# A change to a kernel

A Trainium2 kernel in raw Bass. Each change is traced through the code before it is run; then its result is given, and at the end why.

## The inputs

From the reference program:

~~~python
D_MODEL = 2048
BATCH = 1
SEQ = 256
DEPTH = 2
BRANCH_W = D_MODEL // 2
N_BRANCH = 4
CHUNK = 64
EPS = 1e-6
GDN_HEADS = 8
GDN_DK = BRANCH_W // GDN_HEADS
GDN_CONV = 4
GDN_QKV = 3 * BRANCH_W
HGRN_HEADS = 8
HGRN_DK = BRANCH_W // HGRN_HEADS
S5_GROUP = 16
S5_GROUPS = BRANCH_W // S5_GROUP
S5_STATE = 64
RET_HEADS = 8
RET_DK = BRANCH_W // RET_HEADS
ROPE_BASE = 10000.0
MAX_START = 4096
GATE_COLS = N_BRANCH * D_MODEL
SPLIT_SIZES = (GDN_QKV, GDN_HEADS, GDN_HEADS, BRANCH_W,
               BRANCH_W, BRANCH_W, BRANCH_W, BRANCH_W,
               BRANCH_W, BRANCH_W,
               BRANCH_W, BRANCH_W, BRANCH_W, BRANCH_W,
               GATE_COLS)
N_IN = sum(SPLIT_SIZES)
kernel_name = 'hybrid_gdn_hgrn2_s5_retention_gated_merge'
~~~

The reference program's inputs, by name, type and shape:

~~~text
x: float32 [1, 256, 2048]
positions: int32 [1, 256]
norm_w: float32 [2, 2048]
w_in: float32 [2, 2048, 22544]
gdn_conv_w: float32 [2, 3072, 4]
gdn_a_log: float32 [2, 8]
gdn_dt_bias: float32 [2, 8]
gdn_norm_w: float32 [2, 128]
hgrn_lb_logits: float32 [2, 1024]
hgrn_norm_w: float32 [2, 128]
s5_lambda_re: float32 [2, 64, 64]
s5_lambda_im: float32 [2, 64, 64]
s5_log_dt: float32 [2, 64]
s5_b_re: float32 [2, 64, 64, 16]
s5_b_im: float32 [2, 64, 64, 16]
s5_c_re: float32 [2, 64, 16, 64]
s5_c_im: float32 [2, 64, 16, 64]
s5_d: float32 [2, 1024]
s5_glu_w: float32 [2, 1024, 1024]
s5_glu_b: float32 [2, 1024]
w_branch: float32 [2, 4, 1024, 2048]
w_out: float32 [2, 2048, 2048]
final_norm_w: float32 [2048]
~~~

## The kernel

This version passes the check below. Parts that the changes do not touch are left out, as marked.

~~~python
import math
from contextlib import ExitStack
import numpy as np
import concourse.bass as bass
from concourse import mybir
P = 128
D_MODEL, SEQ, DEPTH = 2048, 256, 2
BRANCH_W = D_MODEL // 2
UNITS = BRANCH_W // P
KT = D_MODEL // P
KB = BRANCH_W // P
EPS = 1e-6
# ... lines 13 to 16 left out
ST = 4
STATE_TILES = ST * UNITS
# ... lines 19 to 30 left out
NB = len(BLOCKS)
# ... lines 32 to 68 left out
GA_N, GB_N, HA_N, RA_N, SA_N = 20, 4, 11, 5, 4
# ... lines 70 to 72 left out
def shape_constants():
# ... lines 74 to 97 left out
    for part, s in ((0, 1.0), (1, -1.0)):
        cmask[:, part, 0] = s * even[:, None]
        cmask[:, part, 1] = s * (1 - even)[:, None]
# ... lines 101 to 107 left out
def trunk_kernel(nc, A, out):
# ... lines 109 to 111 left out
    ctx = ExitStack()
    with ctx:
        def sb(name, shape, dt=f32):
            return ctx.enter_context(nc.sbuf_tensor(name, shape, dt))
        def bank(name):
            return ctx.enter_context(nc.psum_tensor(name, [P, 512], f32))
        def sem(name):
            return ctx.enter_context(nc.semaphore(name))
        with ExitStack() as again:
            y_parts_a, y_parts_b, y_parts_c = (
                again.enter_context(nc.sbuf_tensor(name, shape, f32r)) for name, shape in (
# ... lines 123 to 133 left out
        s5_view = region[:, :].rearrange("p (a t n) -> p a t n", a=6, t=ST)
# ... lines 135 to 141 left out
        ident, upto, neg_upto, after, mask_dt, mask_ds = (sq[:, a, :] for a in range(6))
# ... lines 143 to 172 left out
        s5_par = sb("s5_par", [P, 4, STATE_ROWS + ST])
# ... lines 174 to 206 left out
        h_w = h_att1 = xm[1][:, 1, :]
        h_ms = sb("h_ms", [P, 4])
        junk, h_o = (hsig[:, n, :].rearrange("p (a n) -> p a n", a=2) for n in range(2))
        g_o, r_o = xm
        rx = [sb(f"rx{n}", [P, SEQ]) for n in range(2)]
        rsw = [mix[:, 3, :], sb("rsw1", [P, SEQ])[:, :]]
        rv = sb("rv", [P, 2, P])
        r_att = sb("r_att", [P, 3, P])
        r_st = sb("r_st", [P, 2, 6])
        r_mv = sb("r_mv", [P, 2, 2])
        r_rs = sb("r_rs", [P, 2])
        s_u = in_work(SEQ)
        b_raw = sb("b_raw", [P, 2, ST, S5_GROUP])
        c_raw = sb("c_raw", [P, 2, S5_STATE])
        b_t = sb("b_t", [P, 4, ST, S5_GROUP])
        bc_pad = sb("bc_pad", [P, 4, P])
        bc_T = sb("bc_T", [P, 4, P])
        glu_s = [conv_in[n][:, CONV - 1:] for n in range(2)]
        abT = rx[1][0:2 * UNITS, :]
        assert work_at[0] == 2 * UNITS * SEQ
        rope_at, rope_n, rms = (v.rearrange("p a n -> p (a n)") for v in (rr, vb, vn))
        def in_turn(first, second, s):
            return bass.AP(first.tensor, first.offset, [list(first.ap[0]), [2 * s, P // (2 * s)],
                                                        [second.offset - first.offset + s, 2], [1, s]])
        def blocks_of(v, s):
            return v.rearrange("p (b two s) -> p b two s", two=2, s=s)
        def halves_of(first, second, s):
            return bass.AP(first.tensor, first.offset, [list(first.ap[0]), [second.offset - first.offset, 2],
                                                        [2 * s, P // (2 * s)], [1, s]])
        def y_parts(c):
            hi = (y_parts_b[:, 0], y_parts_b[:, 1], y_parts_a[:, 2],
                  y_parts_c[:, 4096:6144].rearrange("p (u n) -> p u n", u=UNITS))[c]
            return hi, y_parts_a[:, N_BRANCH if c == 2 else c]
# ... lines 240 to 248 stand in the diff
        turn_banks = (SB, HA, GA, GB)
        out_banks = ((PJ[0], PJ[1]), (SA, RA))
        squares_in, consts_in, x_in, pos_in, x_out = (
            sem("squares_in"), sem("consts_in"), sem("x_in"), sem("pos_in"), sem("x_out"))
        s5_in, s5_act, s5_dve = sem("s5_in"), sem("s5_act"), sem("s5_dve")
        vec_in, ab_in, params_in, params_used = sem("vec_in"), sem("ab_in"), sem("params_in"), sem("params_used")
        raw_full = [sem(f"raw_full{s}") for s in range(RING)]
        raw_used = [sem(f"raw_used{s}") for s in range(RING)]
        hi_ready, split_used = sem("hi_ready"), sem("split_used")
        high_negated, low_landed = sem("high_negated"), sem("low_landed")
        h_hi_ready = sem("h_hi_ready")
        y_hi_ready, y_lo_ready = sem("y_hi_ready"), sem("y_lo_ready")
        ret_in = sem("ret_in")
        bc_in, bc_used, bc_padded = sem("bc_in"), sem("bc_used"), sem("bc_padded")
        vec_rowsT, vec_ready = sem("vec_rowsT"), sem("vec_ready")
        s5_rows_ready, s5_rowsT, s5_par_ready = sem("s5_rows_ready"), sem("s5_rowsT"), sem("s5_par_ready")
        x_scaled, x_half, x_summed, x_weighed, final_ready, final_act, final_w_in = (
            sem("x_scaled"), sem("x_half"), sem("x_summed"), sem("x_weighed"), sem("final_ready"), sem("final_act"),
            sem("final_w_in"))
        diag_ready, sq_ready, ms_ready, rms_ready, h_ready = (
            sem("diag_ready"), sem("sq_ready"), sem("ms_ready"), sem("rms_ready"), sem("h_ready"))
        turned, turn_hi, turn_lo = sem("turned"), sem("turn_hi"), sem("turn_lo")
        ab_hi, ab_split, ab_staged, ab_projected = (
            sem("ab_hi"), sem("ab_split"), sem("ab_staged"), sem("ab_projected"))
        ab_written, ab_ready, act_p, dve_p = sem("ab_written"), sem("ab_ready"), sem("act_p"), sem("dve_p")
        g_ready, gc_written, cols_ready = sem("g_ready"), sem("gc_written"), sem("cols_ready")
        pj_read = sem("pj_read")
        ga_w, ga_r = sem("ga_written"), sem("ga_read")
        gb_w, gb_r = sem("gb_written"), sem("gb_read")
        ha_w, ha_r = sem("ha_written"), sem("ha_read")
        ra_w, ra_r = sem("ra_written"), sem("ra_read")
        sa_w, sa_r = sem("sa_written"), sem("sa_read")
        spread_ready, dec_raised, dec_masked = sem("spread_ready"), sem("dec_raised"), sem("dec_masked")
# ... lines 282 to 291 left out
        u_staged, s5_used = sem("u_staged"), sem("s5_used")
# ... lines 293 to 306 left out
        block = ctx.enter_context(nc.Block())
        @block.sync
        def _(sp):
# ... lines 310 to 353 left out
            for c, ready in ((2, final_ready), (0, final_act), (3, final_ready), (1, final_act)):
                sp.wait_ge(ready, 1 if c in (2, 0) else 2)
                n = slice(c * WIDE, (c + 1) * WIDE)
# ... lines 357 to 359 left out
        def _(pool):
            pool.sem_inc(pj_read, 2)
            pool.sem_inc(split_used, RING)
            for s in raw_used + [ga_r, gb_r, ha_r, ra_r, sa_r, gdn_qkv_used, hgrn_used, ret_used, s5_used,
                                 bc_used, params_used]:
                pool.sem_inc(s, 1)
            def s5_matrices(n):
                l, u = n // UNITS, n % UNITS
                n1 = n + 1
                pool.wait_ge(bc_used, n1)
                for a, name in enumerate(("s5_b_re", "s5_b_im")):
                    for j in range(ST):
                        pool.dma_start(b_raw[:, a, j, :], A[name][ds(l, 1), ds(u * (2 * ST) + 2 * j, 2), :, :]
                                       .rearrange("l g p c -> (l g p) c")).then_inc(bc_in, 16)
                for a, name in enumerate(("s5_c_re", "s5_c_im")):
                    pool.dma_start(c_raw[:, a, :], A[name][ds(l, 1), ds(u * (2 * ST), 2 * ST), :, :].rearrange(
                        "l g c p -> (l g c) p")).then_inc(bc_in, 16)
                pool.wait_ge(bc_in, n1 * (16 * (2 * ST + 2)))
                pool.wait_ge(s5_par_ready, 1)
                scale = [s5_par[:, 2 + a, ds(n * ST, ST)].unsqueeze(2).to_broadcast([P, ST, S5_GROUP])
# ... lines 380 to 388 left out
                bview = bc_pad[:, 0:2, :].rearrange("p n (j g c) -> p n j g c", j=ST, g=2)
                for g in range(2):
                    rows_g = slice(64 * g, 64 * g + 64)
# ... lines 392 to 460 left out
        def _(act):
# ... lines 462 to 480 left out
            for l in range(DEPTH):
# ... lines 482 to 505 left out
                def phases(n):
                    for j in range(ST):
                        A_(s5_re[:, j, :], steps[:, :], ACT.Copy, scale=s5_par[:, 1, n * ST + j:n * ST + j + 1])
# ... lines 509 to 519 left out
                def gate_logits():
                    act.wait_ge(ab_projected, l1)
                    A_(abT, RA[0:2 * UNITS, 0:SEQ], ACT.Copy).then_inc(ab_staged, 1)
# ... lines 523 to 543 left out
                for u in range(UNITS):
# ... lines 545 to 547 left out
                    ga0, gb0 = n * GA_N, n * GB_N
                    ha0, sa0, cv0 = n * HA_N, n * SA_N, n * 3
# ... lines 550 to 559 left out
                    def decays_t():
                        act.wait_ge(gb_w, gb0 + 1)
                        A_(dec_t[:, 0:3:2, :], GB[:, 0:2 * P].rearrange("p (a n) -> p a n", a=2), ACT.Exp).then_inc(dec_raised, 1)
                        A_(dec_t[:, 1, :], GB[:, 2 * P:3 * P], ACT.Exp, bias=unit_cols[:, u, C_SUF0:C_SUF0 + 1]).then_inc(gb_r, 1)
                    def decays_s():
                        act.wait_ge(gb_w, gb0 + 2)
                        A_(dec_s[:, :, :], GB[:, 0:2 * P].rearrange("p (a n) -> p a n", a=2), ACT.Exp).then_inc(gb_r, 1)
# ... lines 567 to 570 left out
                    def tap(m, k):
                        part = (1, 0, 2)[m]
                        return conv_w[:, ds(u + part * UNITS, 1), k:k + 1].rearrange("p a b -> p (a b)")
# ... lines 574 to 588 left out
                    def copy_r(s):
                        act.wait_ge(ga_w, ga0 + (4 + 2 * (s - 1)))
                        A_(blocks_of(rr[:, 1, :], 1 << s), in_turn(tt[:, 0, :], tt[:, 1, :], 1 << s), ACT.Copy)
                        A_(rr[:, 0, :], GA[:, 0:P], ACT.Copy).then_inc(ga_r, 1)
                    def values_back(val, staged, stage):
                        act.wait_ge(ra_w, n * RA_N + stage)
                        A_(val[:, :, :], RA[:, 0:2 * P], ACT.Copy).then_inc(ra_r, 1)
# ... lines 596 to 602 left out
                    def stage_bc():
                        act.wait_ge(sa_w, sa0 + 1)
                        A_(bc_T[:, :, :], SA, ACT.Copy).then_inc(sa_r, 1)
                    def stage_u():
                        act.wait_ge(s5_used, n1)
                        A_(s_u[:, :], projected(B_SU), ACT.Copy).then_inc(pj_read, 1)
                        act.drain().then_inc(u_staged, 1)
# ... lines 610 to 699 left out
                    act.wait_ge(ha_w, ha0 + 9)
                    A_(h_att[:, 2, :], HA[:, 0:P], ACT.Copy)
                    A_(h_att1, HA[:, P:2 * P], ACT.Copy)
                    act.drain().then_inc(ha_r, 1)
                    act.wait_ge(gb_w, gb0 + 4)
                    for a in range(2):
                        A_(vb[:, a, :], GB[:, a * P:(a + 1) * P], ACT.Copy, scale=gfac[:, a:a + 1])
# ... lines 707 to 712 left out
                    act.wait_ge(ha_w, ha0 + 10)
                    square_sums(HA, h_ms, (1.0, 1.0))
# ... lines 715 to 721 left out
                    for a in range(2):
                        last = A_(h_o[:, a, :], HA[:, a * P:(a + 1) * P], ACT.Copy, scale=h_ms[:, 2 + a:3 + a])
                    last.then_inc(ha_r, 1)
# ... lines 725 to 731 left out
                    act.wait_ge(ga_w, ga0 + 19)
                    square_sums(GA, g_ms, (gfac[:, 6:7], gfac[:, 7:8]))
# ... lines 734 to 738 left out
                    for a in range(2):
                        last = A_(g_o[:, a, :], GA[:, a * P:(a + 1) * P], ACT.Copy, scale=g_ms[:, 2 + a:3 + a])
                    last.then_inc(ga_r, 1)
# ... lines 742 to 840 left out
        def _(dve):
# ... lines 842 to 948 left out
            def s5_params():
                dve.wait_ge(s5_rowsT, 1)
                CP(s5_par[:, :, 0:STATE_ROWS], GB[:, P:P + 4 * STATE_ROWS].rearrange("p (a n) -> p a n", a=4))
# ... lines 952 to 961 left out
            for l in range(DEPTH):
# ... lines 963 to 967 left out
                CP(vec[:, :], GB[:, 0:V_ROWS]).then_inc(vec_ready, 1)
# ... lines 969 to 993 left out
                def gate_sums():
# ... lines 995 to 997 left out
                    CP(ab[:, :, :], RA[:, SEQ:SEQ + 4 * UNITS].rearrange("p (a n) -> p a n", a=2))
# ... lines 999 to 1035 left out
                def gate_columns():
                    dve.wait_ge(gc_written, l1)
                    G16 = RA[:, 0:2 * UNITS].rearrange("p (a u) -> p u a", a=2)
                    TS(unit_cols[:, :, C_GC0:C_GC1 + 1], G16, 1.0, None, ALU.mult)
                    TS(unit_cols[:, :, C_NGC0:C_NGC1 + 1:2], G16, -1.0, None, ALU.mult)
                    TS(unit_cols[:, :, C_SUF0], RA[:, 2 * UNITS:3 * UNITS], 1.0, None, ALU.mult)
                    dve.drain().then_inc(cols_ready, 1)
                for u in range(UNITS):
                    n = l * UNITS + u
                    n1 = n + 1
                    ga0, gb0, ha0 = n * GA_N, n * GB_N, n * HA_N
                    ra0, sa0, cv0 = n * RA_N, n * SA_N, n * 3
                    def tap(m, k):
                        part = (1, 0, 2)[m]
                        return conv_w[:, ds(u + part * UNITS, 1), k:k + 1].rearrange("p a b -> p (a b)")
                    def conv_taps(m):
                        dve.wait_ge(conv_staged, cv0 + (m + 1))
                        t = (gk, gq, gv)[m]
                        for k in range(CONV - 2, -1, -1):
                            last = STT(t, conv_in[m][:, k:k + SEQ], tap(m, k), t, ALU.mult, ALU.add)
                            if k:
                                dve.drain()
                        last.then_inc(conv_summed, 1)
                    s0 = sl + u * HALVES
                    def ahead(i):
                        split_lo(i + RING, s0, OWN if i + RING in DMA_LOW else HALF)
                    def level_mask(s):
                        TT(blocks_of(xm[s % 2][:, 0, :], 1 << s), in_turn(am[:, 0, :], am[:, 1, :], 1 << s),
                           in_turn(lower[:, s, :], upper[:, s + 1, :], 1 << s), ALU.mult)
                    def invert(s):
                        if s + 1 < LEVELS:
                            level_mask(s + 1)
                        dve.wait_ge(ga_w, ga0 + (5 + 2 * (s - 1)))
                        if s + 1 < LEVELS:
                            for m in range(2):
                                t = in_turn(tt[:, 2 * m, :], tt[:, 2 * m + 1, :], 1 << s)
                                TT(t, t, blocks_of(GA[:, m * P:(m + 1) * P], 1 << s), ALU.subtract)
                        else:
                            t = tt[:, 1:4:2, P // 2:P]
                            TT(t, t, GA[:, 0:P].rearrange("p (a n) -> p a n", a=2), ALU.subtract)
# ... lines 1076 to 1082 stand in the diff
                        TT(s5_p[:, 2:4], im, s5_cos[:, j], ALU.mult)
                        TT(s5_q[:, 2:4], re, s5_sin[:, j], ALU.mult).then_inc(sa_r, 1)
                        dve.drain()
                    def s5_add(half):
                        j = slice(2 * half, 2 * half + 2)
                        TT(s5_re[:, j], s5_p[:, 0:2], s5_q[:, 0:2], ALU.add)
                        TT(s5_im[:, j], s5_p[:, 2:4], s5_q[:, 2:4], ALU.subtract)
                        dve.drain()
                    def s5_scan(half):
                        for j in range(2 * half, 2 * half + 2):
                            mag = s5_par[:, 0, ds(l * STATE_TILES + u * ST + j, 1)].to_broadcast([P, SEQ])
                            for v in (s5_re, s5_im):
                                nc.vector.tensor_tensor_scan(v[:, j, :], mag, v[:, j, :], 0.0, ALU.mult, ALU.add)
                    def s5_back(step):
                        dve.drain()
                        a, b, c, op = ((s5_p, s5_re, s5_cos, ALU.mult), (s5_q, s5_im, s5_sin, ALU.mult),
                                       (s5_p, s5_p, s5_q, ALU.subtract), (s5_re, s5_re, s5_sin, ALU.mult),
                                       (s5_im, s5_im, s5_cos, ALU.mult), (s5_q, s5_im, s5_re, ALU.add))[step]
                        TT(a, b, c, op)
                        if step == 5:
                            dve.drain().then_inc(x_re_im_ready, 1)
                    def h_scores(stage):
                        dve.wait_ge(ha_w, ha0 + (stage + 1))
                        if stage == 0:
                            TT(hq[:, :], hq[:, :], hf[:, :], ALU.mult)
                        else:
                            s = 1 << (stage - 1)
                            tot = hf[:, 0:SEQ:s].rearrange("p (b two) -> p b two", two=2)
                            nblk = SEQ // (2 * s)
                            q2 = hq[:, :].rearrange("p (b two s) -> p b two s", two=2, s=s)[:, :, 1, :]
                            k2 = hk[:, :].rearrange("p (b two s) -> p b two s", two=2, s=s)[:, :, 0, :]
                            TT(q2, q2, tot[:, :, 0:1].to_broadcast([P, nblk, s]), ALU.mult)
                            TT(k2, k2, tot[:, :, 1:2].to_broadcast([P, nblk, s]), ALU.mult)
# ... lines 1116 to 1121 left out
                        if stage == 0:
                            nc.vector.copy_predicated(
                                h_att[:, 0:2, :], upper[:, 0, :].unsqueeze(1).to_broadcast([P, 2, P]),
                                HA[:, 0:2 * P].rearrange("p (a n) -> p a n", a=2))
                        else:
                            nc.vector.copy_predicated(
                                halves_of(h_att[:, 0, :], h_att[:, 1, s:P], s),
                                halves_of(lower[:, stage - 1, :], upper[:, stage, s:P], s),
                                HA[:, 0:P].rearrange("p (a b s) -> p a b s", a=2, s=s))
                        dve.drain().then_inc(ha_r, 1)
                    def rope(m):
                        dve.wait_ge(rope_staged, n * 2 + (m + 1))
                        TT(rx[m][:, :], rx[m][:, :], rope_cos[:, :], ALU.mult)
                        TT(rsw[m], rsw[m], rope_sin[:, :], ALU.mult)
                        dve.drain()
                        last = TT(rx[m][:, :], rx[m][:, :], rsw[m], ALU.add)
                        return last
                    def finish(branch, bank_, weight):
                        dst = yT[:, branch, ds(u, 1), :].rearrange("p a n -> p (a n)")
                        if weight is None:
                            return TT(dst, bank_[:, 0:SEQ], dst, ALU.mult)
                        return STT(dst, bank_[:, 0:SEQ], vec[:, weight:weight + 1], dst, ALU.mult, ALU.mult)
                    if u == 0:
                        ahead(0)
                        if n == 0:
                            s5_ratio()
                        ahead(1)
                        gate_sums()
                        if n:
                            dve.wait_ge(sincos_ready, n1)
                            s5_turn(0)
                        gate_steps()
                        if n:
                            s5_add(0)
                        else:
                            s5_params()
                        ahead(2)
                        gate_columns()
                        conv_taps(0)
                        ahead(3)
                        ahead(4)
                        conv_taps(1)
                        ahead(5)
                        bounds()
                        ahead(6)
                        if n == 0:
                            rope_angles()
                            s5_phases(0)
                    else:
                        ahead(0)
                        ahead(1)
                        dve.wait_ge(sincos_ready, n1)
                        s5_turn(0)
                        ahead(2)
                        s5_add(0)
                        conv_taps(0)
                        ahead(3)
                        ahead(4)
                        s5_turn(1)
                        conv_taps(1)
                        ahead(5)
                        s5_add(1)
                        ahead(6)
                    dve.wait_ge(gb_w, gb0 + 3)
                    TS(gnorm[:, :], GB[:, 0:4], EPS, None, ALU.add).then_inc(gb_r, 1)
                    dve.drain().then_inc(gsum_ready, 1)
                    dve.wait_ge(gnorm_ready, n1)
                    TT(gfac[:, 0:2], gnorm[:, 0:2], unit_cols[:, u, C_BETA0:C_BETA1 + 1], ALU.mult)
                    TS(gfac[:, 6:8], gnorm[:, 2:4], DK_SCALE, None, ALU.mult)
                    dve.drain()
                    TT(gfac[:, 2:4], gfac[:, 0:2], gnorm[:, 0:2], ALU.mult)
                    dve.drain()
                    TS(gfac[:, 4:6], gfac[:, 2:4], -1.0, None, ALU.mult)
                    dve.wait_ge(ga_w, ga0 + 1)
                    dve.wait_ge(gb_r, gb0 + 3)
                    for a in range(2):
                        STT(am[:, a, :], GA[:, a * P:(a + 1) * P], gfac[:, 2 + a:3 + a], dec_s[:, a, :],
                            ALU.mult, ALU.mult)
                    TT(kx[:, :], GA[:, 2 * P:3 * P], dec_t[:, 1, :], ALU.mult).then_inc(ga_r, 1)
# ... lines 1201 to 1203 left out
                    dve.wait_ge(ga_w, ga0 + 2)
                    dve.wait_ge(dec_masked, n1)
                    TT(g_att[:, :, :].rearrange("p a n -> p (a n)"), GA[:, 0:3 * P],
                       dec_t[:, :, :].rearrange("p a n -> p (a n)"), ALU.mult)
                    dve.drain().then_inc(ga_r, 1)
                    ahead(8)
                    TT(tt[:, 0:4:2, :], ident.unsqueeze(1).to_broadcast([P, 2, P]), xm[0][:, :, :], ALU.subtract)
                    dve.wait_ge(ga_w, ga0 + 3)
                    CP(am[:, 1, :], GA[:, 2 * P:3 * P])
                    STT(tt[:, 1:4:2, :], GA[:, 0:2 * P].rearrange("p (a n) -> p a n", a=2), -1.0,
                        ident.unsqueeze(1).to_broadcast([P, 2, P]), ALU.mult, ALU.add)
                    dve.drain()
                    level_mask(1)
                    dve.drain().then_inc(ga_r, 1)
                    if u:
                        s5_scan(0)
                        ahead(9)
                        s5_scan(1)
                        invert(1)
                        dve.wait_ge(hq_staged, n1)
                        h_scores(0)
                        ahead(10)
                        h_scores(1)
                        ahead(11)
                        invert(2)
                        h_scores(2)
                        ahead(12)
                        h_scores(3)
                        ahead(13)
                    else:
                        if n == 0:
                            dve.wait_ge(sincos_ready, n1)
                            s5_turn(0)
                            ahead(9)
                            s5_add(0)
                        else:
                            s5_turn(1)
                            ahead(9)
                            s5_add(1)
                        ahead(10)
                        invert(1)
                        dve.wait_ge(hq_staged, n1)
                        h_scores(0)
                        if n == 0:
                            s5_turn(1)
                        else:
                            s5_scan(0)
                        ahead(11)
                        if n == 0:
                            s5_add(1)
                            rope_factors()
                        h_scores(1)
                        ahead(12)
                        invert(2)
                        h_scores(2)
                        if n == 0:
                            s5_scan(0)
                        ahead(13)
                        h_scores(3)
                        s5_scan(1)
                    invert(3)
                    h_scores(4)
                    ahead(14)
                    s5_back(0)
                    ahead(15)
                    h_scores(5)
                    conv_taps(2)
                    ahead(16)
                    invert(4)
                    h_scores(6)
                    rope(0)
                    ahead(17)
                    h_scores(7)
                    rope(1)
                    dve.drain().then_inc(roped, 1)
# ... lines 1279 to 1285 left out
                    TT(r_att[:, 0:2, :].rearrange("p a n -> p (a n)"), RA[:, 0:2 * P], ret_decay[:, :], ALU.mult)
                    TT(r_att[:, 2, :], RA[:, 2 * P:3 * P], ret_decay[:, 0:P], ALU.mult)
# ... lines 1288 to 1292 left out
                    dve.wait_ge(ga_w, ga0 + 16)
                    CP(vn[:, 0, :], GA[:, 0:P])
                    dve.drain().then_inc(ga_r, 1)
                    dve.wait_ge(ra_w, ra0 + 4)
                    for a in range(2):
                        nc.vector.bn_stats(r_st[:, a, :], RA[:, a * P:(a + 1) * P])
# ... lines 1299 to 1306 left out
                    dve.wait_ge(ga_w, ga0 + 17)
                    STT(vt[:, :], GA[:, 0:P], gfac[:, 5:6], vb[:, 1, :], ALU.mult, ALU.add)
                    dve.drain().then_inc(ga_r, 1)
                    dve.wait_ge(r_rs_ready, n1)
                    for a in range(2):
                        TS(r_o[:, a, :], RA[:, a * P:(a + 1) * P], r_mv[:, a, 0:1], r_rs[:, a:a + 1],
# ... lines 1313 to 1316 left out
                    dve.wait_ge(ga_w, ga0 + 18)
                    CP(vn[:, 1, :], GA[:, 0:P])
                    dve.drain().then_inc(ga_r, 1)
                    dve.wait_ge(ha_w, ha0 + 11)
                    dve.wait_ge(hz_staged, n1)
                    finish(1, HA, V_HNW).then_inc(ha_r, 1)
# ... lines 1323 to 1325 left out
                    dve.wait_ge(sa_w, sa0 + 4)
                    STT(yT[:, 2, ds(u, 1), :].rearrange("p a n -> p (a n)"), s_u[:, :],
                        vec[:, ds(u + V_S5D, 1)], SA[:, 0:SEQ], ALU.mult, ALU.add).then_inc(sa_r, 1)
# ... lines 1329 to 1332 left out
                    finish(3, RA, None).then_inc(ra_r, 1)
                    ahead(26)
                    ahead(27)
                    dve.wait_ge(ga_w, ga0 + 20)
                    dve.wait_ge(gz_staged, n1)
                    finish(0, GA, V_GNW).then_inc(ga_r, 1)
# ... lines 1339 to 1413 left out
                for c in range(CHUNKS):
                    for j in range(OUT_SLOT0 + c * GATE_SLOTS, OUT_SLOT0 + (c + 1) * GATE_SLOTS):
# ... lines 1416 to 1422 left out
                        if c == CHUNKS - 1 and j == OUT_SLOT0 + c * GATE_SLOTS + 3:
                            mean_part(l1 + 1)
                            if l1 == DEPTH:
                                dve.wait_ge(final_w_in, 16)
                                for b in range(CHUNKS - 1):
                                    n = slice(b * WIDE, (b + 1) * WIDE)
# ... lines 1429 to 1434 left out
            n = slice((CHUNKS - 2) * WIDE, (CHUNKS - 1) * WIDE)
# ... lines 1436 to 1438 left out
            n = slice((CHUNKS - 1) * WIDE, CHUNKS * WIDE)
# ... lines 1440 to 1443 left out
        def _(pe):
            def MM(o, w, m, start=True, stop=True):
                return nc.tensor.matmul(o, w, m, start=start, stop=stop)
            TR = nc.tensor.transpose
            pe.wait_ge(squares_in, 16)
            def three_pass(o, w, k, h, first, last):
                (wh, wl), (mh, ml) = w(k), h(k)
                MM(o, wh, mh, first, False)
                MM(o, wh, ml, False, False)
                return MM(o, wl, mh, False, last)
            for l in range(DEPTH):
# ... lines 1455 to 1457 left out
                MM(GB[:, 0:V_ROWS], vec_rows[:, :], ident[0:V_ROWS, 0:V_ROWS]).then_inc(vec_rowsT, 1)
# ... lines 1459 to 1471 left out
                def s5_rows_turn():
                    pe.wait_ge(s5_rows_ready, 1)
                    for a in range(4):
                        last = MM(GB[:, P + a * STATE_ROWS:P + (a + 1) * STATE_ROWS], s5_rows[:, a, :],
                                  ident[0:STATE_ROWS, 0:STATE_ROWS])
                    last.then_inc(s5_rowsT, 1)
                def ab_project():
                    pe.wait_ge(ab_split, l1)
                    for k in range(KT):
                        last = three_pass(
                            RA[:, 0:SEQ],
# ... lines 1483 to 1485 left out
                def ab_turn():
                    pe.wait_ge(ab_staged, l1)
                    for a in range(2):
                        last = MM(RA[:, SEQ + a * AB:SEQ + (a + 1) * AB], abT[:, a * P:(a + 1) * P], ident[0:AB, 0:AB])
                    last.then_inc(ab_written, 1)
                def gate_sums():
                    pe.wait_ge(g_ready, l1)
                    MM(RA[:, 0:2 * UNITS], upto, gate_g[:, :, :].rearrange("p a u -> p (a u)"))
                    MM(RA[:, 2 * UNITS:3 * UNITS], after, gate_g[:, 0, :]).then_inc(gc_written, 1)
                for u in range(UNITS):
                    n = l * UNITS + u
                    n1 = n + 1
                    pj0, ga0, gb0, ha0 = n * NB, n * GA_N, n * GB_N, n * HA_N
                    ra0, sa0, cv0 = n * RA_N, n * SA_N, n * 3
# ... lines 1500 to 1504 left out
                            pe.wait_ge(pj_read, pj0 + (b + 1))
                        def is_split(j):
                            pe.wait_ge(raw_used[j % RING], r0 + (j // RING + 2))
                        is_split(i)
                        for k in range(HALF):
                            if i in DMA_LOW and k == OWN:
                                pe.wait_ge(low_landed, 16 * lows_made(n, i))
                            if u == 0 and b == 0 and k % 2 == 0:
                                pe.wait_ge(h_ready, x0 + (h * HALF + k) // 2 + 1)
                            last = three_pass(o[:, 0:SEQ], lambda k: (w_hi[i % RING][:, k, :], w_lo[i % RING][:, k, :]),
                                              k, lambda k: (h_hi[:, h * HALF + k, :], h_lo[:, h * HALF + k, :]),
                                              h == 0 and k == 0, h == 1 and k == HALF - 1)
                        last.then_inc(split_used, 1)
                    def gdn_bank(stage):
                        pe.wait_ge(ga_r, ga0 + (stage + 1))
                    def g_decay_t():
                        pe.wait_ge(cols_ready, l1)
                        pe.wait_ge(spread_ready, n1)
                        pe.wait_ge(gb_r, gb0 + 1)
                        for a in range(2):
                            MM(GB[:, a * P:(a + 1) * P], g_later[:, a, :], upto)
                        MM(GB[:, 2 * P:3 * P], g_bc, upto).then_inc(gb_w, 1)
                    def g_decay_s():
                        pe.wait_ge(gb_r, gb0 + 2)
                        for a in range(2):
                            last = MM(GB[:, a * P:(a + 1) * P], upto, g_later[:, a, :])
                        last.then_inc(gb_w, 1)
                    def g_norms():
                        pe.wait_ge(conv_done, cv0 + 2)
                        pe.wait_ge(gb_r, gb0 + 3)
                        for m, t in enumerate((gk2, gq2)):
                            for a in range(2):
                                last = MM(GB[:, 2 * m + a:2 * m + a + 1], t[:, a * P:(a + 1) * P], ones[:, 0:1])
# ... lines 1538 to 1543 stand in the diff
                    def g_values():
                        pe.wait_ge(conv_done, cv0 + 3)
                        pe.wait_ge(gb_r, gb0 + 4)
                        for a in range(2):
                            last = TR(GB[:, a * P:(a + 1) * P], gv[:, a * P:(a + 1) * P], ident)
                        last.then_inc(gb_w, 1)
                    def g_gram_q():
                        gdn_bank(1)
                        MM(GA[:, 0:2 * P], gk[:, 0:P], gq)
                        MM(GA[:, 2 * P:3 * P], gk[:, P:2 * P], gq[:, P:2 * P]).then_inc(ga_w, 1)
                    def g_first():
                        gdn_bank(2)
                        TR(GA[:, 0:P], xm[0][:, 1, :], ident)
                        TR(GA[:, P:2 * P], xm[0][:, 0, :], ident)
                        TR(GA[:, 2 * P:3 * P], am[:, 1, :], ident).then_inc(ga_w, 1)
                    def g_tx(s):
                        gdn_bank(3 + 2 * (s - 1))
                        MM(blocks_of(GA[:, 0:P], 1 << s), xm[s % 2][:, 0, :],
                           in_turn(tt[:, 2, :], tt[:, 3, :], 1 << s)).then_inc(ga_w, 1)
                    def g_txt(s):
                        gdn_bank(4 + 2 * (s - 1))
                        if s + 1 < LEVELS:
                            MM(GA[:, 0:P], rr[:, 0, :], rr[:, 1, :])
                            MM(GA[:, P:2 * P], rr[:, 1, :], rr[:, 0, :]).then_inc(ga_w, 1)
                        else:
                            MM(GA[:, 0:P // 2], rr[:, 0, :], rr[:, 1, P // 2:P])
                            MM(GA[:, P // 2:P], rr[:, 1, :], rr[:, 0, P // 2:P]).then_inc(ga_w, 1)
                    def g_new0():
                        gdn_bank(15)
                        MM(GA[:, 0:P], tt[:, 3, :], vb[:, 0, :]).then_inc(ga_w, 1)
                    def g_cross():
                        gdn_bank(16)
                        MM(GA[:, 0:P], kx[:, :], vn[:, 0, :]).then_inc(ga_w, 1)
                    def g_new1():
                        gdn_bank(17)
                        MM(GA[:, 0:P], tt[:, 1, :], vt[:, :]).then_inc(ga_w, 1)
                    def attend(o, att, val):
                        MM(o[:, 0:P], att[0], val[:, 0, :])
                        MM(o[:, P:2 * P], att[1], val[:, 0, :], True, False)
                        return MM(o[:, P:2 * P], att[2], val[:, 1, :], False, True)
                    def to_channels(o, src, used):
                        TR(o[:, 0:P], src[:, 0, :], ident).then_inc(used, 1)
                        return TR(o[:, P:2 * P], src[:, 1, :], ident)
                    def g_out():
                        gdn_bank(18)
                        attend(GA, [g_att[:, m, :] for m in range(3)], vn).then_inc(ga_w, 1)
                    def g_turn():
                        gdn_bank(19)
                        to_channels(GA, g_o, gdn_qkv_used).then_inc(ga_w, 1)
                    def s_turn():
                        pe.wait_ge(bc_padded, n1)
                        pe.wait_ge(sa_r, sa0 + 1)
                        for a in range(4):
                            last = TR(SA[:, a * P:(a + 1) * P], bc_pad[:, a, :], ident)
                        last.then_inc(sa_w, 1)
                    def s_bu(half):
                        pe.wait_ge(u_staged, n1)
                        pe.wait_ge(sa_r, sa0 + (2 + half))
# ... lines 1602 to 1612 stand in the diff
                        for j in range(ST):
                            rows_ = slice(32 * j, 32 * j + 32)
                            MM(SA[rows_, 0:SEQ], bc_T[:, 2, rows_], s5_p[:, j, :], True, False)
                            last = MM(SA[rows_, 0:SEQ], bc_T[:, 3, rows_], s5_q[:, j, :], False, True)
                        last.then_inc(sa_w, 1)
                    def h_pairs(stage):
                        if stage == 0:
                            pe.wait_ge(hq_staged, n1)
                            pe.wait_ge(hf_hk_ready, n1)
                        pe.wait_ge(ha_r, ha0 + (stage + 1))
                        if stage == 0:
                            MM(HA[:, 0:P], hk[:, P:2 * P], hq[:, P:2 * P])
                            MM(HA[:, P:2 * P], hk[:, 0:P], hq[:, 0:P]).then_inc(ha_w, 1)
                        else:
                            s = 1 << (stage - 1)
                            MM(HA[:, 0:P].rearrange("p (a b s) -> p a b s", a=2, s=s),
                               h_w, halves_of(hk[:, P:2 * P], hq[:, s:P], s)).then_inc(ha_w, 1)
                    def h_cross():
                        pe.wait_ge(ha_r, ha0 + 9)
                        MM(HA[:, 0:P], hk[:, 0:P], hq[:, P:2 * P])
                        TR(HA[:, P:2 * P], h_att[:, 0, :], ident).then_inc(ha_w, 1)
                    def h_out():
                        pe.wait_ge(hv_staged, n * 2 + 2)
                        pe.wait_ge(ha_r, ha0 + 10)
                        attend(HA, (h_att[:, 1, :], h_att[:, 2, :], h_att1), hv).then_inc(ha_w, 1)
                    def h_turn():
                        pe.wait_ge(ha_r, ha0 + 11)
                        to_channels(HA, h_o, hgrn_used).then_inc(ha_w, 1)
                    def values(val, staged, stage):
                        pe.wait_ge(staged, n * 2 + 1)
                        pe.wait_ge(ra_r, ra0 + stage)
                        for a in range(2):
                            last = TR(RA[:, a * P:(a + 1) * P], val[:, a, :], ident)
                        last.then_inc(ra_w, 1)
                    def r_scores():
                        pe.wait_ge(roped, n1)
                        pe.wait_ge(ra_r, ra0 + 2)
                        MM(RA[:, 0:2 * P], rx[1][:, 0:P], rx[0][:, :])
                        MM(RA[:, 2 * P:3 * P], rx[1][:, P:2 * P], rx[0][:, P:2 * P]).then_inc(ra_w, 1)
                    def r_out():
                        pe.wait_ge(rv_staged, n * 2 + 2)
                        pe.wait_ge(ra_r, ra0 + 4)
                        attend(RA, [r_att[:, m, :] for m in range(3)], rv).then_inc(ra_w, 1)
                    def r_turn():
                        pe.wait_ge(ra_r, ra0 + 5)
                        to_channels(RA, r_o, ret_used).then_inc(ra_w, 1)
                    if u == 0:
                        project(0)
                        project(1)
                        ab_project()
                        if l:
                            s_turn()
# ... lines 1665 to 1671 stand in the diff
                        project(4)
# ... lines 1673 to 1681 stand in the diff
                        if l == 0:
                            s_bu(0)
                        project(7)
                    else:
                        project(0)
                        s_turn()
# ... lines 1688 to 1698 stand in the diff
                    g_norms()
                    g_gram_k()
                    project(8)
                    g_gram_q()
                    project(9)
                    g_first()
                    project(10)
                    g_tx(1)
                    if n == 0:
                        s_bu(1)
                    project(11)
                    g_txt(1)
                    h_pairs(0)
                    project(12)
                    g_tx(2)
                    h_pairs(1)
                    project(13)
                    g_txt(2)
                    h_pairs(2)
                    project(14)
                    values(hv, hv_staged, 1)
                    g_tx(3)
                    h_pairs(3)
                    project(15)
                    g_txt(3)
                    h_pairs(4)
                    project(16)
                    g_tx(4)
                    h_pairs(5)
                    project(17)
                    g_txt(4)
                    h_pairs(6)
                    project(18)
# ... lines 1732 to 1762 left out
                def wide(i, banks, k0, hi, lo, first, last_k, half=False):
# ... lines 1764 to 1768 left out
                    for j, a in order:
# ... lines 1770 to 1772 left out
                        MM(banks[a][:, :], mh, wh, first and j == 0, False)
# ... lines 1774 to 1799 left out
                pe.wait_ge(ha_r, l1 * (UNITS * HA_N) + 1)
# ... lines 1801 to 1860 left out
~~~

## The check

Each version is built for the chip and then run in the instruction-level simulator with its race detector on. The run must end, and the outputs must be finite and agree with the reference within bounds. A version can fail by a data race, a semaphore race, a deadlock, NaN or inf, wrong values, a read of memory that it has not written, or a refusal by the build. The simulator fills memory that was never written with NaN and refuses most reads of bytes that still belong to an earlier tile.

## Change 1, to the kernel above

~~~diff
--- before.py
+++ after.py
@@ -240,9 +240,9 @@
         def y_whole(c):
             return zs if c == 2 else yT[:, c]
         PJ = [bank("PJ0"), bank("PJ1")]
-        GA, GB, HA, RA = (bank(n) for n in ("GA", "GB", "HA", "RA"))
-        S2 = ctx.enter_context(nc.psum_tensor("S2", [P, 2, 512], f32))
-        SA, SB = S2[:, 0, :], S2[:, 1, :]
+        GB, RA = bank("GB"), bank("RA")
+        S4 = ctx.enter_context(nc.psum_tensor("S4", [P, ST, 512], f32))
+        SA, SB, HA, GA = (S4[:, j, :] for j in range(ST))
         x_banks = (GA, HA, SA, SB, RA, PJ[1])
         gate_banks = ((SB, HA), (PJ[0], PJ[1]))
         branch_banks = ((GA, GB), (SA, RA))
@@ -1076,7 +1076,8 @@
                         dve.drain().then_inc(ga_r, 1)
                     def s5_turn(half):
                         j = slice(2 * half, 2 * half + 2)
-                        re, im = S2[:, :, 0:SEQ], S2[:, :, SEQ:2 * SEQ]
+                        states = S4[:, j, :] if n else S4[:, 0:2, :]
+                        re, im = states[:, :, 0:SEQ], states[:, :, SEQ:2 * SEQ]
                         dve.wait_ge(sa_w, sa0 + (2 + half))
                         TT(s5_p[:, 0:2], re, s5_cos[:, j], ALU.mult)
                         TT(s5_q[:, 0:2], im, s5_sin[:, j], ALU.mult)
@@ -1538,6 +1539,8 @@
                         last.then_inc(gb_w, 1)
                     def g_gram_k():
                         gdn_bank(0)
+                        if n:
+                            pe.wait_ge(sa_r, sa0 + 3)
                         for a in range(2):
                             MM(GA[:, a * P:(a + 1) * P], gk[:, a * P:(a + 1) * P], gk[:, a * P:(a + 1) * P])
                         MM(GA[:, 2 * P:3 * P], gk[:, 0:P], gk[:, P:2 * P]).then_inc(ga_w, 1)
@@ -1602,11 +1605,24 @@
                         for i in range(2):
                             j = 2 * half + i
                             rows_ = slice(32 * j, 32 * j + 32)
-                            first = MM(S2[:, i, 0:SEQ], bc_T[rows_, 0, :], s_u[rows_, :])
+                            first = MM(S4[:, i, 0:SEQ], bc_T[rows_, 0, :], s_u[rows_, :])
                             if half == 0 and i == 0:
                                 first.then_inc(bc_used, 1)
-                            last = MM(S2[:, i, SEQ:2 * SEQ], bc_T[rows_, 1, :], s_u[rows_, :])
+                            last = MM(S4[:, i, SEQ:2 * SEQ], bc_T[rows_, 1, :], s_u[rows_, :])
                         last.then_inc(sa_w, 1)
+                    def s_bu_all():
+                        pe.wait_ge(u_staged, n1)
+                        pe.wait_ge(sa_r, sa0 + 2)
+                        pe.wait_ge(ha_r, ha0 + 1)
+                        pe.wait_ge(ga_r, ga0 + 1)
+                        for part in range(2):
+                            for j in range(ST):
+                                rows_ = slice(32 * j, 32 * j + 32)
+                                last = MM(S4[:, j, part * SEQ:(part + 1) * SEQ], bc_T[rows_, part, :], s_u[rows_, :])
+                                if part == 0 and j == 0:
+                                    last.then_inc(bc_used, 1)
+                                if part == 1 and j % 2:
+                                    last.then_inc(sa_w, 1)
                     def s_cx():
                         pe.wait_ge(x_re_im_ready, n1)
                         pe.wait_ge(sa_r, sa0 + 4)
@@ -1665,7 +1681,7 @@
                         project(2)
                         ab_turn()
                         if l:
-                            s_bu(0)
+                            s_bu_all()
                         project(3)
                         if l == 0:
                             s5_rows_turn()
@@ -1673,9 +1689,7 @@
                         gate_sums()
                         project(5)
                         g_decay_t()
-                        if l:
-                            s_bu(1)
-                        else:
+                        if l == 0:
                             s_turn()
                         project(6)
                         g_decay_s()
@@ -1688,11 +1702,10 @@
                         project(1)
                         g_decay_t()
                         project(2)
-                        s_bu(0)
+                        s_bu_all()
                         g_decay_s()
                         project(3)
                         project(4)
-                        s_bu(1)
                         project(5)
                         project(6)
                         project(7)
~~~

### Trace

1. The hunks in order.
   - Hunk 1: `GA`, `HA`, `SA`, `SB` become views of one tensor `S4` `[P, 4, 512]`. Index 0 is SA, 1 is SB, 2 is HA, 3 is GA. `GB` and `RA` stay single banks.
   - Hunk 2: `s5_turn(half)` reads `S4[:, j, :]` with `j = slice(2*half, 2*half+2)` for n > 0, and banks 0:2 for n = 0.
   - Hunk 3: `g_gram_k` gains `pe.wait_ge(sa_r, sa0 + 3)` for n > 0.
   - Hunk 4: `s_bu` writes `S4[:, i, ...]`. The new `s_bu_all` writes banks 0..3, waits on `u_staged`, `sa_r`, `ha_r`, `ga_r`, and increments `bc_used` once and `sa_w` twice.
   - Hunks 5 to 7: for l = 1, u = 0, `s_bu_all` stands where `s_bu(0)` was and `s_bu(1)` goes. For u > 0 the same happens.

2. Space and legality. The banks before are PJ0, PJ1, GA, GB, HA, RA and two in S2, eight in all. After, they are PJ0, PJ1, GB, RA and four in S4, eight again. Each slice `S4[:, j, part*256:(part+1)*256]` is 1 KiB inside one 2 KiB bank, so each matmul output stays in one bank. Row tile 32j writes only bank j, so `s_bu_all` never sends two row tiles to one bank. The DVE reads `[P, 2, 256]` of PSUM with SBUF as the second input, so there is one PSUM tensor input per instruction, as the Trainium skill's PSUM page requires. This closes.

3. Counts of `sa_w`. Per unit there are `s_turn` 1, `s_bu_all` 2 and `s_cx` 1, which gives SA_N = 4. In `s_bu_all`, part 1 with j = 1 brings `sa_w` to sa0+2, and part 1 with j = 3 brings it to sa0+3. `s5_turn(0)` waits for sa0+2 and needs banks 0 and 1, both parts of which are issued by then. The same skill page says matmuls start and complete in program order. `s5_turn(1)` waits for sa0+3 and needs banks 2 and 3. The producer side closes on these lines.

4. Counts of `sa_r`. The pool seeds 1. `stage_bc` brings it to sa0+2, `s5_turn(0)` to sa0+3, `s5_turn(1)` to sa0+4, and the STT into `yT[:, 2]` to sa0+5. `s_bu_all` waits for sa0+2, which is `stage_bc` done. `s_cx` waits for sa0+4. The new wait of `g_gram_k` is sa0+3, which proves only that `s5_turn(0)` is done. Bank GA is read by `s5_turn(1)`, whose increment is sa0+4. Is the read of GA ordered before `g_gram_k` by something else?

5. Case u > 0, for instance n = 1. The DVE order is `s5_turn(0)`, `ahead(2)`, `s5_add(0)`, `conv_taps(0)`, `ahead(3)`, `ahead(4)`, `s5_turn(1)`, `conv_taps(1)`. `s5_turn` ends in `dve.drain()`, and `conv_taps(1)` then raises `conv_summed`. PE runs `g_norms` just before `g_gram_k`, with `pe.wait_ge(conv_done, cv0 + 2)`, the second convolution of the unit. The lines that raise `conv_done` are left out, but its printed use, with `gk2` and `gq2` as operands, places it after both taps. So GA and HA are read before `g_gram_k`, and `h_pairs(0)` comes later still on PE. On this reading u > 0 closes through `conv_done`, not through the new wait.

6. Entry to `s_bu_all` for u > 0. `ha_r >= ha0+1` is met by `finish(1, HA, ...)` of unit n−1, and `ga_r >= ga0+1` by `finish(0, GA, ...)` of the same unit. Their inputs come from unit n−1. In n = 1 the values are ga_r 21 and ha_r 12: 1 from the pool plus 20 and 11. No cycle appears, since `s5_turn(0)` of unit n already followed those finishes on DVE.

7. Entry at n = 8 (l = 1, u = 0). The layer tail uses HA, GA, SA and SB under lines left out. `s_bu_all` follows `project(0)` and `project(1)`, which wait on every part of `h_ready`, and h is computed from those sums. The details of those reads are left out, and nothing printed contradicts the order.

8. `s5_turn(1)` at n = 8. In DVE's u == 0 prefix with n = 8, only `s5_turn(0)` and `s5_add(0)` are called. `conv_taps(1)` comes without `s5_turn(1)`. The second turn stands far below, in the branch `else: s5_turn(1)`, `ahead(9)`, `s5_add(1)`, after the waits `ga_w >= ga0+1`, `ga0+2` and `ga0+3`. No hunk moves it. So step 5's ordering does not exist for this unit.

9. PE at n = 8, with ga0 = 160, sa0 = 32, ha0 = 88. `s_bu_all` fills SA, SB, HA, GA and raises `sa_w` to 35. `g_gram_k` waits for `ga_r >= 161` (met), and `sa_r >= 35`, met by `s5_turn(0)`. It then writes GA columns 0:384 over the state of j = 3. DVE consumes that as the gram matrix and raises `ga_r` to 162. `g_gram_q` overwrites columns 0:384 again and `ga_r` becomes 163. `g_first` transposes into the same columns, and DVE's `level_mask(1)` with `dve.drain().then_inc(ga_r, 1)` makes it 164. Only then does `s5_turn(1)` read `S4[:, 2:4, :]`, that is HA and GA. Its `re` for j = 3 is GA 0:256, now all of `g_first`'s output, and its `im` has half of it. The values are certain to be wrong on every schedule.

10. Is that read also unordered with a write? The next PE writer of GA is `g_tx(1)`: `gdn_bank(3)` waits for `ga_r >= ga0 + 4` = 164. That increment is the drain directly before `s5_turn(1)`, so it says nothing of the turn's reads. Between `g_first` and `g_tx(1)` PE has only `project(10)`. Its printed waits are on `pj_read`, `raw_used` and, for i in DMA_LOW, `low_landed`. `raw_used` for slot 10 belongs to split work issued no later than `ahead(9)`. Could that be `ahead(9)` itself, after the turn? `ahead(i)` splits i + RING, and `is_split(10)` needs the split of item 10, made by `ahead(10 − RING)`, which is earlier than `ahead(9)` for RING ≥ 2. The value of RING is left out, but `raw_full` and `raw_used` with `i % RING` make it a ring. `ahead(10)` is after the turn, yet it serves a later item. So `g_tx(1)` may write GA columns 0:128 while the two `re` reads of `s5_turn(1)` are in flight. No semaphore joins them, and the Trainium skill counts a TensorE write against a VectorE read in one bank and quadrant as a collision.

11. HA at n = 8. `h_pairs(0)` waits for `ha_r >= 89`, met since unit 7, and for `hq_staged` and `hf_hk_ready`, neither raised by the turn. Before it, `g_txt(1)` waits for `ga_r >= 165`, raised by ACT's `copy_r(1)` after `ga_w` 164 from `g_tx(1)`. None of these depends on `s5_turn(1)`, so HA has the same missing edge, further down PE's queue.

12. n = 0: `g_gram_k` adds no wait, `s_bu(half)` uses banks 0 and 1, and `s5_turn` reads `S4[:, 0:2, :]`. This equals the earlier routing with `sa_r` sa0+2 and sa0+3. `bc_used` is raised once in both forms, on the first matmul after `s_turn`.

13. Ranking. Units 1 to 7 appear ordered. At unit 8, GA's state tile is overwritten before its reader and, in the same place, the read has no edge against `g_tx(1)` (and HA's none against `h_pairs(0)`). The wrong numbers are certain but would be seen only when the outputs are compared at the end. The unordered PSUM read and write is met by the race detector during the run. The forecast is a failure by data race on GA (or HA) in the first unit of layer 1, with wrong values as the alternative should the accesses not be reported.

Verdict before the run: it fails with a data race (chance of passing: 3 in 100).

### Result

The version failed with a data race.

~~~text
PsumBankConflict: PSUM bank conflict (core 0): DVE READ(S4) and the earlier PE WRITE(S4) both use PSUM bank 7, partitions 0-31, and nothing orders them: the earlier instruction is PE instruction #9492 and engine DVE is only synchronized with PE instructions through #9467.
Prior Instruction I-25271 :  PE Matmult wait:S[ga_read]>=164 out=[dt.float32@S4_set+1536:[[2048, 128], [1, 128]]] in=[dt.float32@work_set+1792:[[4096, 128], [4, 32], [130, 2], [1, 2]], dt.float32@work_set+1280:[[4096, 128], [1, 128]]] start_tensor_calc=True stop_tensor_calc=True tile_size=(128, 128) tile_position=(0, 0)  update:S[ga_written]++1
Current Instruction I-11687 : DVE TensorTensor wait:S[sa_written]>=35 out=[dt.float32@region_set+4096:[[6144, 128], [1, 512]]] in=[dt.float32@S4_set+1024:[[2048, 128], [512, 2], [1, 256]], dt.float32@region_set+512:[[6144, 128], [1, 512]]] op=AluOpType.mult 
~~~

## Trying a fix

Steps 8 to 10 found this fault. The PE `Matmult` waiting for `ga_read` >= 164 is `g_tx(1)`, and the DVE `TensorTensor` waiting for `sa_written` >= 35 is the late `s5_turn(1)` of n = 8, reading `S4` bank 7, GA. The turn must precede `g_gram_k`, whose `sa0 + 3` counts only the first turn.

~~~diff
--- before.py
+++ after.py
@@ -1162,6 +1162,10 @@
                         ahead(3)
                         ahead(4)
+                        if n:
+                            s5_turn(1)
                         conv_taps(1)
                         ahead(5)
+                        if n:
+                            s5_add(1)
                         bounds()
                         ahead(6)
@@ -1239,7 +1243,5 @@
                             s5_add(0)
                         else:
-                            s5_turn(1)
                             ahead(9)
-                            s5_add(1)
                         ahead(10)
                         invert(1)
@@ -1541,5 +1543,5 @@
                         gdn_bank(0)
                         if n:
-                            pe.wait_ge(sa_r, sa0 + 3)
+                            pe.wait_ge(sa_r, sa0 + 4)
                         for a in range(2):
                             MM(GA[:, a * P:(a + 1) * P], gk[:, a * P:(a + 1) * P], gk[:, a * P:(a + 1) * P])
~~~

Unit 8 now turns its second half before `conv_taps(1)`, as units 1 to 7 do, and `g_gram_k` waits for `sa0 + 4`, which covers the GA and HA reads. The turn needs only `sa_w` 35 from `s_bu_all`, so no cycle appears, and all counts stay. The main risk is that the left-out `bounds()` may use the second halves of `s5_re` or `s5_im` as scratch. Faults later in layer 1 may also have been hidden. Chance of passing: 87 in 100.

The patched version passed the check.

The passing run bears out that reading `S4` early in unit 8 leaves the reused banks ordered; the patched version was not run on a chip. The forecast's risk about the left-out `bounds()` did not show. This is a cure. The `sa0 + 4` wait orders `g_gram_k`, and PE's later HA writes, directly after the second turn. The need for the new wait is not proven; step 5's order through `conv_done`, whose raising is left out, may already be enough. The new wait without the move would deadlock at unit 8, since the late turn stands behind DVE's wait for `ga0 + 1` on `ga_w`, which `g_gram_k` itself raises. What is given up is the late place of the turn in unit 8.

## Why change 1 failed

The deciding rule, from the race detector's message and the Trainium skill's PSUM page, is that two engines may not use one bank and quadrant unordered. Before the change the late turn read `S2`, whose next writer `s_cx` waits for sa0+4.

A chip would be harmed: by the code's order the state is lost on every schedule, and the skill page gives a collision error besides if the two accesses overlap in time (not run).

The trace in hindsight. The deciding steps that hold are 8 to 10. The run confirms the missing edge across `project(10)`, which step 10 had argued with RING unprinted. One side remark is false and harmless: step 12 puts the raise of `bc_used` "on the first matmul after `s_turn`", but `project` and decay matmuls stand between, and it is the first matmul of `s_bu(0)` or of `s_bu_all`.

Step 5 rests on the left-out raising of `conv_done`, step 7 on the left-out layer tail. Step 11, with "HA has the same missing edge", passes over `project(11)` and its `is_split` wait, and rests on left-out raisers; the message shows only bank 7, so whether HA raced in the failing version stays open. The overwriting of step 9 follows from printed lines but was not reported. The patched version has none of these late reads of GA or HA.

To carry over. When a result is moved into PSUM banks that another chain reuses, trace the last reader in every branch of the loop, the first unit of a layer included, and check that the reuser is ordered after that reader, by its own wait or by a chain through others, and not only after an earlier half.
